# A change to a kernel

A Trainium2 kernel in raw Bass. Each change is traced through the code before it is run; then its result is given, and at the end why.

## The inputs

From the reference program:

~~~python
D_MODEL = 1024
BATCH = 1
SEQ = 128
DEPTH = 1
DEC_BATCH = 1
DEC_SEQ = 512
PAST_LEN = 128
GRID_W = 64
N_HEADS_M = 8
HEAD_DIM_M = 128
D_MLSTM = N_HEADS_M * HEAD_DIM_M
CHUNK = 64
POOL_WINDOWS = (2, 4, 8, 16)
N_POOL_GROUPS = 4
POOL_GROUP_DIM = 128
D_POOL = N_POOL_GROUPS * POOL_GROUP_DIM
N_EXPERT_GROUPS = 4
EXPERTS_PER_GROUP = 4
N_EXPERTS = N_EXPERT_GROUPS * EXPERTS_PER_GROUP
D_EXPERT = 512
TOP_K_IN_GROUP = 2
IN_SPLITS = (D_MLSTM, D_MLSTM, D_MLSTM, D_MLSTM, 4 * N_HEADS_M, D_POOL, D_MODEL, D_MODEL)
D_IN = 4 * D_MLSTM + 4 * N_HEADS_M + D_POOL + 2 * D_MODEL
GATE_OFFSET = 4 * D_MLSTM
EPS = 1e-6
NEG = -1e30
kernel_name = "hybrid_mlstm_pool_hiermoe_diffusion_step"
~~~

The reference program's inputs, by name, type and shape:

~~~text
x_prompt: float32 [1, 128, 1024]
x_sample: float32 [1, 512, 1024]
state_C: float32 [1, 1, 2, 8, 128, 128]
state_n: float32 [1, 1, 2, 8, 128]
state_m: float32 [1, 1, 2, 8]
c: float32 [1, 1024]
c_ctx: float32 [1024]
w_mod: float32 [1, 1024, 6144]
b_mod: float32 [1, 6144]
g_norm1: float32 [1, 1024]
w_in: float32 [1, 1024, 6688]
b_in: float32 [1, 6688]
gn_gain: float32 [1, 1024]
w_pool_grp: float32 [1, 4, 128, 128]
pool_scale: float32 [1, 512]
w_proj_a: float32 [1, 1024, 1024]
w_proj_b: float32 [1, 512, 1024]
w_out: float32 [1, 1024, 1024]
g_norm2: float32 [1, 1024]
w_router_grp: float32 [1, 1024, 4]
b_router_grp: float32 [1, 4]
w_router_exp: float32 [1, 1024, 4, 4]
b_router_exp: float32 [1, 4, 4]
w_exp_gate: float32 [1, 16, 1024, 512]
w_exp_up: float32 [1, 16, 1024, 512]
w_exp_down: float32 [1, 16, 512, 1024]
g_final: float32 [1024]
~~~

## The kernel

This version passes the check below. Parts that the changes do not touch are left out, as marked.

~~~python
import concourse.bass as bass
from concourse import mybir
from contextlib import ExitStack
import numpy as np
F32 = mybir.dt.float32
F32R = mybir.dt.float32r
I32 = mybir.dt.int32
BF16 = mybir.dt.bfloat16
ALU = mybir.AluOpType
ACT = mybir.ActivationFunctionType
AX = mybir.AxisListType.X
P = 128
D = 1024
KT = D // P
TC, TL = 128, 512
T = TC + TL
NT = T // P
# ... lines 18 to 30 left out
EG, EE = 4, 4
NE = EG * EE
DE = 512
FT = DE // P
SLOTS = 128
ROUNDS = -(-T // SLOTS)
ECH = 6
ERAW, ESPL = 6, 4
RCH = NE * ECH
# ... lines 40 to 54 left out
C_ID, C_ONE, C_FWD, C_BWD, C_STRICT, C_IOTA, C_NEGF, C_NEGB = (P * i for i in range(8))
# ... lines 56 to 67 left out
S_END = S_BR + 24
class Steps:
    def __init__(self, eng, sem):
        self.eng, self.sem, self.base, self.n = eng, sem, 0, 0
    def on(self, ins):
        ins.then_inc(self.sem, 1)
        self.n += 1
    def wait(self):
        self.eng.wait_ge(self.sem, self.base + self.n)
    def do(self, ins):
        self.on(ins)
        self.wait()
# ... lines 80 to 99 left out
def expert_at(p):
    return (p % EG) * EE + p // EG
# ... lines 102 to 105 left out
def layer_kernel(nc, x_d, small_d, wst_d, wg_d, wpool_d, st_d, rcnt_d,
                 wexp_d, xt_d, gf_d, bv_d, y_d, so_d, mo_d):
    ctx = ExitStack()
    with ctx:
        base = -(-nc.sbuf_base // 32) * 32
        ctx.enter_context(nc.sbuf_tensor("arena", [P, 207 * 256], F32))
        def at(name, kib, shape, dt=F32):
            return nc.alloc_sbuf_tensor_at(name, shape, dt, offset=base + int(kib * 1024))
        def sem(name):
            return ctx.enter_context(nc.semaphore(name))
        small = at("small", 0, [P, S_END])
# ... lines 117 to 121 left out
        ident, ones = cst[:, C_ID:C_ID + P], cst[:, C_ONE:C_ONE + P]
        iota = cst[:, C_IOTA:C_IOTA + P]
# ... lines 124 to 133 left out
        mlast = at("mlast", 7.125, [R16, 4])
        edge = at("edge", 7.15625, [R16, 2, 4])
# ... lines 136 to 142 stand in the diff
        hhi = at("hhi", 72, [P, KT, T], F32R)
        hlo = at("hlo", 92, [P, KT, T], F32R)
# ... lines 145 to 172 left out
        S = [at("S0", TMP, [P, NT, P]), at("S1", 67, [P, NT, P])]
# ... lines 174 to 194 left out
        s2 = at("s2", 140, [P, 2, D])
        tmpt = at("tmpt", 148, [P, D])
# ... lines 197 to 203 stand in the diff
        elo = wlo + olo
        onehot = at("onehot", 104, [P, 2, NT, P], F32R)
# ... lines 206 to 209 left out
        aTl = [at("aTl", 110, [P, FT, SLOTS], F32R)] * (NE - 1) + [at("aTl_last", 112, [P, FT, SLOTS],
                                                                    F32R)]
# ... lines 212 to 217 stand in the diff
        gfin = at("gfin", 16, [P, D])
        rowB = at("rowB", 52, [P, NT, D])
        sqf = at("sqf", 72, [P, D], BF16)
        RT = 148
        r5 = at("r5", RT + 0.5, [P, 12, NT])
        goh = at("goh", RT + 0.75, [P, NT, EG])
# ... lines 224 to 227 left out
        t4 = at("t4", RT + 1.5, [P, NT, EE])
        t5 = at("t5", RT + 1.625, [P, NT, EE])
        t16 = at("t16", RT + 1.75, [P, NT, EG, EE])
        am = at("am", RT + 2.125, [P, NT + 1, NE])
        t4e = at("t4e", RT + 3.5, [P, NT, EG])
        mab = at("mab", RT + 2.875, [P, 2, NT, NE])
        pay = at("pay", 204, [P, 2, NT, 2, NE], F32R)
        rkab = at("rkab", 205.25, [P, 2, NT, NE])
        rank = at("rank", 205.875, [P, 2, NT])
        wab = at("wab", 205.9375, [P, 2, NT])
# ... lines 238 to 242 left out
        h2scr = nc.dram_tensor("h2scr", (T, D), F32, kind="Internal").ap()
        yscr = nc.dram_tensor("yscr", (1 + 2 * T, D), F32, kind="Internal").ap()
        ps = ctx.enter_context(nc.psum_tensor("ps", [P, 8, 512], F32))
# ... lines 246 to 251 left out
        d_const, d_st_wp, d_pool, d_xr, d_ms, d_row, d_ga, d_tail = (
            sem(n) for n in ("d_const", "d_st_wp", "d_pool", "d_xr", "d_ms", "d_row", "d_ga",
                             "d_tail"))
        d_xg, d_h2 = ([sem(f"{n}{s}") for s in range(2)] for n in ("d_xg", "d_h2"))
        d_sc = sem("d_sc")
        d_gb = [sem(f"d_gb{t}") for t in range(NT)]
        d_x = [sem(f"d_x{k}") for k in range(KT // 2)]
        raw_full = [sem(f"raw_full{s}") for s in range(NRAW)]
        raw_free = [sem(f"raw_free{s}") for s in range(NRAW)]
        hi_ready = sem("hi_ready")
        blk_ready, pair_free = sem("blk_ready"), [sem(f"pair_free{s}") for s in range(4)]
        o_hi, o_lo, s_sqh = sem("o_hi"), sem("o_lo"), sem("s_sqh")
        s_csil, s_sq, s_ssq, s_rstd, s_hn, s_hhi, s_hlo = (sem(n) for n in (
            "s_csil", "s_sq", "s_ssq", "s_rstd", "s_hn", "s_hhi", "s_hlo"))
        d_wg, s_gain = sem("d_wg"), sem("s_gain")
        s_wgh, s_wgl, s_gps, s_gate, s_lsg, s_grow, s_gtok = (sem(n) for n in (
            "s_wgh", "s_wgl", "s_gps", "s_gate", "s_lsg", "s_grow", "s_gtok"))
        s_init, s_mrow, s_modT = sem("s_init"), sem("s_mrow"), sem("s_modT")
        d_vb, d_rows = sem("d_vb"), sem("d_rows")
        d_nm, d_wib = [sem(f"d_nm{s}") for s in range(2)], sem("d_wib")
        q_ready, q_free, q_used, m_done, s_mT, v_ready, v_free, o_ready, o_free, s_gT = (
            sem(n) for n in ("q_ready", "q_free", "q_used", "m_done", "s_mT",
                             "v_ready", "v_free", "o_ready", "o_free", "s_gT"))
        s_mask, s_dc, s_cs, s_exp, s_qd, s_sc, s_sev, s_p, s_pv, pv_free, st_free, s_den = (
            sem(n) for n in ("s_mask", "s_dc", "s_cs", "s_exp", "s_qd", "s_sc", "s_sev", "s_p", "s_pv",
                             "pv_free", "st_free", "s_den"))
        s_o, s_hd, s_yh, s_yl = (sem(n) for n in ("s_o", "s_hd", "s_yh", "s_yl"))
        s_pool, s_ybh, s_mg, s_mgh, s_mgl, s_mst = (sem(n) for n in (
# ... lines 280 to 288 stand in the diff
            sem(n) for n in ("e_hi", "e_lo", "e_mm", "e_th", "e_act", "e_part", "e_aTp", "e_aTh",
                             "e_aTl", "e_xT", "e_xgh", "e_xgl", "e_y"))
# ... lines 291 to 296 stand in the diff
        E_U, E_PL, E_B, E_A, E_OUT = 2, 28, 34, 42, 50
        E_TH = [6, 7] + list(range(8, 24, 2)) + list(range(24, 28)) + [32, 33]
# ... lines 299 to 302 left out
            eng.wait_ge(pair_free[e % 4], e // 4 + 2)
        def gate_at(f):
# ... lines 305 to 312 stand in the diff
            for k in range(0, KT, 2):
                sp.dma_start(xT[:, k:k + 2, :], x_d[:, k:k + 2, :]).then_inc(d_x[k // 2], 16)
            sp.dma_start(wgr[:, :, :], wg_d).then_inc(d_wg, 16)
            for s in range(NRAW):
# ... lines 317 to 322 stand in the diff
                if c == AT_G + 4:
                    sp.wait_ge(blk_ready, E_U + 2)
                sp.dma_start(raw[s][:, :], wst_d[c, :, :]).then_inc(raw_full[s], 16)
                if c == m2_at(0) + 1:
                    sp.dma_start(vb[:, :], bv_d.partition_broadcast(P)).then_inc(d_vb, 16)
            sp.wait_ge(s_mgl, KT)
            sp.dma_start(xr[:, :, :], xt_d).then_inc(d_xr, 16)
            sp.wait_ge(d_ms, 16)
            def broadcast_row(dst, v, c):
                row = modscr[v * 2 * KT + c * KT:v * 2 * KT + (c + 1) * KT, :]
                return sp.dma_start(dst, row.rearrange("k p -> (k p)").partition_broadcast(P))
            for v, dst in ((0, g1), (1, g2), (2, s2)):
                for c in range(2):
                    broadcast_row(dst[:, c, :], v, c).then_inc(d_row, 16)
            last_round = sp.alloc_register("sp_rounds")
            sp.reg_mov(last_round, 1)
            with sp.Fori(0, last_round) as r:
                for i in range(RCH):
                    s = i % ERAW
                    if i < NRAW:
# ... lines 343 to 349 stand in the diff
                        sp.wait_ge(t_sq, NT + 1)
                    elif i == ERAW:
# ... lines 352 to 370 stand in the diff
            sp.wait_ge(s_out, 16 * NT)
            sp.wait_ge(s_sto, 32)
        @block.gpsimd
        def _(gp):
# ... lines 375 to 379 left out
            def load_maxima(h):
                if h >= 2:
                    gp.wait_ge(s_mask, 2 * h - 2)
                gp.dma_start(nm[h % 2][:, :, :], negscr.rearrange("(d h) t -> h d t", h=H)[h, :, :]
                             .partition_broadcast(P)).then_inc(d_nm[h % 2], 16)
            def load_inter(h):
                if h:
                    gp.wait_ge(s_qd, h)
                gp.dma_start(wib[:, :, :], wiscr.rearrange("(d h) t -> h d t", h=H)[h, :, :]
                             .partition_broadcast(P)).then_inc(d_wib, 16)
# ... lines 390 to 404 left out
            gp.dma_start(rcnt[:, :, :], rcnt_d).then_inc(d_pool, 16)
            gp.wait_ge(pv_free, H * NT)
            gp.wait_ge(d_pool, 16)
            for g, w in enumerate(WIN):
# ... lines 409 to 441 left out
                st.do(gp.tensor_tensor(ul, mean_l, ul, ALU.subtract))
# ... lines 443 to 451 left out
                st.do(gp.tensor_tensor(U[:, g, 0:TC], CP[1 - src][:, 0:TC], U[:, g, 0:TC],
# ... lines 453 to 471 stand in the diff
                    ap=slot_rows[:, 0, e:e + 1], axis=0)).then_inc(d_xg[p % 2], 16)
            def scatter(r, p):
# ... lines 474 to 479 stand in the diff
                gp.indirect_dma_start(yscr, bass.IndirectOffsetOnAxis(
                    ap=slot_rows[:, 1, e:e + 1], axis=0), yb[p % 2][:, :], None).then_inc(d_sc, 16)
# ... lines 482 to 488 stand in the diff
                        gp.wait_ge(s_idx, 2 * r + 2)
                    if p + 3 < NE:
                        gather(r, p + 3)
                    if p:
                        scatter(r, p - 1)
                    if p == 13:
                        gp.dma_start(rowA[:, :, :], yscr[1:1 + T, :].rearrange(
                            "(t p) d -> p t d", p=P)).then_inc(d_ga, 16)
                scatter(r, NE - 1)
                gp.wait_ge(d_sc, r * (16 * NE) + 16 * NE)
                gp.sem_inc(y_sent, 1)
                gp.wait_ge(s_cnt, 1)
                gp.reg_load(last_round, rounds_i[0:1, 0:1])
        @block.scalar
        def _(act):
            for s in range(4):
                act.sem_inc(pair_free[s], 2 if s < E_U else 1)
            act.sem_inc(q_free, 3)
            st = Steps(act, a_steps)
            def split_hi(c, dst):
                act.wait_ge(raw_full[raw_slot(c)], (raw_use(c) + 1) * 16)
                act.activation(dst[:, :], raw[raw_slot(c)][:, :], ACT.Copy).then_inc(hi_ready, 1)
# ... lines 511 to 520 left out
            act.activation(wgh[:, :, :], wgr[:, :, :], ACT.Copy).then_inc(s_wgh, 1)
# ... lines 522 to 525 left out
            for i in range(4):
# ... lines 527 to 529 left out
                act.activation(mrow1[:, i % 2, :], ps[:, 4, :], ACT.Copy).then_inc(s_mrow, 1)
                act.wait_ge(s_gain, i + 1)
                for k in (2 * i, 2 * i + 1):
# ... lines 533 to 537 left out
                    act.activation(hhi[:, k, :], hn[:, k, :], ACT.Copy).then_inc(s_hhi, 1)
# ... lines 539 to 553 left out
            def mod_row2(i):
# ... lines 555 to 557 left out
                act.activation(mrow[:, :], ps[:, 6, :], ACT.Copy).then_inc(s_mrow, 1)
# ... lines 559 to 626 left out
            def final_state(h):
                act.wait_ge(s_pv, 6 * h + 6)
                act.activation(stC[:, :, h, :], ps[:, ST_BANK, 0:2 * V1].rearrange(
                    "p (d n) -> p d n", n=V1), ACT.Copy).then_inc(st_free, 1)
# ... lines 631 to 697 left out
            for j in range(N_A + 2):
# ... lines 699 to 705 left out
                for k in ks:
                    act.wait_ge(s_mg, k + 1)
                    act.activation(mgh[:, k, :], TH[:, gate_at(k), :], ACT.Copy).then_inc(s_mgh, 1)
# ... lines 709 to 719 left out
            def token_store(t):
                act.wait_ge(t_h2, 2 * t + (4 if t == NT - 1 else 2))
                act.dma_start(h2scr[t * P:(t + 1) * P, :], ht[t % 2][:, :]).then_inc(d_h2[t % 2], 16)
            def token_T(t):
# ... lines 724 to 728 left out
                act.activation(h2T[t % 2][:, :, :], ps[:, 6:8, :].rearrange("p b (k n) -> p (b k) n", n=P),
                               ACT.Copy).then_inc(t_ht, 1)
# ... lines 731 to 755 left out
            for b in range(2):
                act.wait_ge(t_tp, NT + b)
                act.activation(h2T[0][:, 4 * b:4 * b + 4, :], ps[:, 6 + b, :].rearrange(
                    "p (k n) -> p k n", n=P), ACT.Copy).then_inc(t_ht, 1)
            token_store(NT - 1)
            act.wait_ge(t_mm, NT + 1)
            act.sem_inc(e_mm, ESPL)
            act.sem_inc(e_y, 1)
            act.sem_inc(f_a, NT)
            last_round = act.alloc_register("act_rounds")
            act.reg_mov(last_round, 1)
            with act.Fori(0, last_round) as r:
                def expert_hi(i):
                    s = i % ERAW
                    act.wait_ge(e_full[s], (r * (RCH // ERAW) + i // ERAW + 1) * 16)
# ... lines 771 to 777 stand in the diff
                    act.wait_ge(e_mm, r * RCH + gate_up_at(p) + 2 + ESPL)
                    act.activation(th[:, :], ps[:, 2 * (p % 2), :], ACT.Tanh, scale=0.5)\
                       .then_inc(e_th, 1)
                def inner_hi(p):
                    act.wait_ge(e_aTp, r * NE + p + 1)
                    act.activation(aTh[p][:, :, :].rearrange("p f n -> p (f n)"), ps[:, 2 * (p % 2), :],
                                   ACT.Copy).then_inc(e_aTh, 1)
                def rows_out(p):
                    act.wait_ge(e_mm, r * RCH + down_at(p) + 2 + ESPL)
                    act.wait_ge(y_sent, r * NE + p + 1)
                    act.activation(yb[p % 2][:, :].rearrange("p (a n) -> p a n", a=2), ps[:, 4:6, :],
                                   ACT.Copy).then_inc(e_y, 1)
                def scale_rows(ts):
# ... lines 791 to 803 stand in the diff
                    c = gate_up_at(p) + 4
                    expert_hi(c)
# ... lines 806 to 813 left out
                    if 0 < p < NE - 1:
                        tokens_hi(p + 1)
# ... lines 816 to 821 stand in the diff
                inner_hi(NE - 1)
                rows_out(NE - 2)
                scale_rows(range(2, NT))
                rows_out(NE - 1)
                act.wait_ge(s_cnt, 1)
                act.reg_load(last_round, rounds_i[0:1, 0:1])
            act.preload_act_table_set(LN_EXP)
            for t in range(NT):
                act.wait_ge(f_y, 2 * t + 2)
                act.activation(sqf[:, :], xr[:, t, :], ACT.Square,
# ... lines 832 to 835 left out
        def _(dve):
            st = Steps(dve, v_steps)
            def split_lo(c, hi, lo):
                s = raw_slot(c)
                dve.wait_ge(hi_ready, split_no(c))
                dve.tensor_tensor(lo[:, :], raw[s][:, :], f32(hi[:, :]), ALU.subtract)\
                   .then_inc(raw_free[s], 1)
            def by(ap, shape):
                return ap.broadcast_to(shape)
            dve.sem_inc(v_free, 6)
# ... lines 846 to 968 left out
            dve.sem_inc(s_mst, 1)
# ... lines 970 to 976 left out
            def mask_maxima(h):
# ... lines 978 to 980 left out
                for d in range(2):
                    neg = cst[:, (C_NEGF, C_NEGB)[d]:(C_NEGF, C_NEGB)[d] + P]
                    dve.tensor_tensor(nmd[:, d, :].rearrange("p (t n) -> p t n", n=P),
                                      nm[h % 2][:, d, :].rearrange("p (t n) -> p t n", n=P),
                                      by(neg.unsqueeze(1), [P, NT, P]), ALU.add).then_inc(s_mask, 1)
# ... lines 986 to 994 left out
            def chunk_states(h):
                dve.wait_ge(s_dc, h + 1)
                st.wait()
                for x in range(3):
                    for d in range(2):
                        t = x if d == 0 else 2 - x
                        prev = cs[h % 2][:, d, x - 1, :] if x else stC[:, d, h, :]
                        ins = dve.scalar_tensor_tensor(
# ... lines 1003 to 1010 left out
            def products(h):
                dve.wait_ge(s_sev, 3 * h + 3)
                for d in range(2):
                    dve.wait_ge(s_exp, 2 * h + d + 1)
                    ins = dve.tensor_tensor(DG[h % 2][d][:, :, :], DG[h % 2][d][:, :, :],
# ... lines 1016 to 1043 left out
            def gate_lo(f):
# ... lines 1045 to 1049 left out
                dve.tensor_tensor(owl[:, o:o + D], raw[raw_slot(c)][:, o:o + D], f32(owh[:, o:o + D]),
                                  ALU.subtract).then_inc(raw_free[raw_slot(c)] if f % 2 else o_lo, 1)
# ... lines 1052 to 1094 left out
            def pooled_lo():
                for g in range(NG):
                    dve.wait_ge(s_ybh, g + 1)
                    dve.scalar_tensor_tensor(halves(ybl[:, g, :]), pair(E_PL + g),
                                             col[:, P_S + g:P_S + g + 1], halves(f32(ybh[:, g, :])),
                                             ALU.mult, ALU.subtract).then_inc(pair_free[(E_PL + g) % 4], 1)
# ... lines 1101 to 1108 left out
            for k in range(KT):
                dve.wait_ge(s_yh, k + 1)
                dve.scalar_tensor_tensor(hlo[:, k, :], Y[:, k, :], half_gn[:, k:k + 1],
                                         f32(hhi[:, k, :]), ALU.mult, ALU.subtract).then_inc(s_yl, 1)
# ... lines 1113 to 1119 left out
            for k in range(KT):
# ... lines 1121 to 1129 left out
                if k % 2 == 1:
# ... lines 1131 to 1133 left out
                    for kk in (k - 1, k):
                        dve.wait_ge(s_mgh, kk + 1)
                        dve.tensor_tensor(mgl[:, kk, :], TH[:, gate_at(kk), :], f32(mgh[:, kk, :]),
                                          ALU.subtract).then_inc(s_mgl, 1)
# ... lines 1138 to 1141 left out
            def two(ap):
                return ap.rearrange("p (a n) -> p a n", a=2)
            def residual(t):
# ... lines 1145 to 1151 left out
                dve.tensor_tensor(xr[:, t, :], xr[:, t, :], tmpt[:, :], ALU.add).then_inc(t_xr, 1)
            def modulate(t):
                c = min(t, 1)
                dve.wait_ge(t_rs, t + 1)
                if t >= 2:
                    dve.wait_ge(t_tp, t - 1)
                    dve.wait_ge(d_h2[t % 2], 16 * (t // 2))
# ... lines 1159 to 1189 left out
            dve.wait_ge(d_h2[last % 2], 16 * (last // 2))
# ... lines 1191 to 1201 left out
            gm, se, v1, v2, ed, pw, wa, wb = (r5[:, i, :] for i in range(8))
            def over(ap, n):
                return by(ap.unsqueeze(2), [P, NT, n])
# ... lines 1205 to 1214 left out
            gl = lg[:, :, 0:EG]
            st.do(dve.tensor_reduce(gm, gl, AX, ALU.max))
            first_max(goh[:, :, :], gl, gm)
            le = lg[:, :, EG:].rearrange("p t (g e) -> p t g e", g=EG)
            gb = by(goh[:, :, :].unsqueeze(3), [P, NT, EG, EE])
# ... lines 1220 to 1222 left out
            st.do(dve.tensor_reduce(v1, les[:, :, :], AX, ALU.max))
            first_max(o1[:, :, :], les[:, :, :], v1)
            st.do(dve.scalar_tensor_tensor(les[:, :, :], o1[:, :, :], NEG, les[:, :, :],
                                           ALU.mult, ALU.add))
            st.do(dve.tensor_reduce(v2, les[:, :, :], AX, ALU.max))
            first_max(o2[:, :, :], les[:, :, :], v2)
# ... lines 1229 to 1237 stand in the diff
                st.on(dve.tensor_tensor(mab[:, x, :, :].rearrange("p t (g e) -> p t g e", g=EG),
                                        by(oa[:, x, :, :].unsqueeze(2), [P, NT, EG, EE]), gb, ALU.mult))
            st.wait()
            four = [P, 2, NT, NE]
            def payload(x):
                rows = cst[:, C_TOK + 2 * NT * x:C_TOK + 2 * NT * (x + 1)].rearrange("p (t v) -> p t v", v=2)
# ... lines 1244 to 1250 stand in the diff
            st.do(dve.tensor_reduce(thr[:, 5:6], ps[:, 1, NT * NE:NT * NE + NE], AX, ALU.max))
            st.on(dve.tensor_scalar(thr[:, 0:5], cst[:, C_THR:C_THR + ROUNDS], thr[:, 5:6], None,
                                    ALU.is_lt))
            st.do(dve.tensor_reduce(rank[:, :, :], rkab[:, :, :, :], AX, ALU.add))
# ... lines 1255 to 1261 stand in the diff
            last_round = dve.alloc_register("dve_rounds")
            dve.reg_mov(last_round, 1)
            with dve.Fori(0, last_round) as r:
                def small(ins, k):
                    ins.then_inc(v_item, 1)
                    dve.wait_ge(v_item, r * ROUND_STEPS + k)
                def expert_lo(i):
                    s = i % ERAW
                    dve.wait_ge(e_hi, r * RCH + i + 1)
                    dve.tensor_tensor(elo[i % ESPL][:, :], eraw[s][:, :], f32(ehi[i % ESPL][:, :]),
                                      ALU.subtract).then_inc(e_free[s], 1)
                def tokens_lo(p):
# ... lines 1274 to 1276 left out
                    dve.tensor_tensor(lo, ps[:, 6:8, :], f32(hi), ALU.subtract).then_inc(e_xgl, 1)
# ... lines 1278 to 1281 left out
                def inner_up(p):
                    dve.wait_ge(e_part, r * NE + p + 1)
                    dve.wait_ge(e_mm, r * RCH + gate_up_at(p) + 4 + ESPL)
                    dve.tensor_tensor(act_[:, :], act_[:, :], ps[:, 2 * (p % 2) + 1, :], ALU.mult)\
                       .then_inc(e_act, 1)
                def inner_lo(p):
                    dve.wait_ge(e_aTh, r * NE + p + 1)
                    dve.tensor_tensor(aTl[p][:, :, :].rearrange("p f n -> p (f n)"),
# ... lines 1290 to 1295 stand in the diff
                    small(dve.scalar_tensor_tensor(pw, r5[:, 9, :], 1.0, se, ALU.add, ALU.mult), 2)
                    small(dve.reciprocal(wa, pw), 3)
                    small(dve.tensor_scalar(wa, wa, 0.5, None, ALU.mult), 4)
                    small(dve.tensor_tensor(wb, wa, r5[:, 9, :], ALU.mult), 5)
                    dve.tensor_tensor(t5[:, :, :], o1[:, :, :], over(wa, EE), ALU.mult).then_inc(v_item, 1)
                    small(dve.tensor_tensor(les[:, :, :], o2[:, :, :], over(wb, EE), ALU.mult), 7)
                    small(dve.tensor_tensor(t5[:, :, :], t5[:, :, :], les[:, :, :], ALU.add), 8)
                    w8 = t16[:, :, :, :].rearrange("p t g e -> p (t g e)")[:, 0:2 * NT * EE].rearrange(
                        "p (x t e) -> p x t e", x=2, e=EE)
                    small(dve.tensor_tensor(w8, oa[:, :, :, :], by(t5[:, :, :].unsqueeze(1),
                                                                   [P, 2, NT, EE]), ALU.mult), 9)
                    dve.tensor_reduce(wab[:, :, :], w8, AX, ALU.add).then_inc(s_wab, 1)
                dve.wait_ge(e_mm, r * RCH + ESPL)
                wide = [P, NT, P]
                def choice(x):
                    dve.tensor_tensor(onehot[:, x, :, :], by(iota.unsqueeze(1), wide),
                                      by(rank[:, x, :].unsqueeze(2), wide), ALU.is_equal)\
                       .then_inc(s_oh, 1)
                def first_lo(b):
                    dve.wait_ge(e_xgh, r * (NE + 1) + b + 1)
                    ks = slice(4 * b, 4 * b + 4)
                    dve.tensor_tensor(xgl[0][:, ks, :], ps[:, 6 + b, :].rearrange("p (k n) -> p k n", n=P),
                                      f32(xgh[0][:, ks, :]), ALU.subtract).then_inc(e_xgl, 1)
                slots = slot_rows[:, :, :].rearrange("p v (g e) -> p (v g) e", e=EE)
                found = [ps[:, 4 + i, 0:2 * NE].rearrange("p (n e) -> p n e", e=EE) for i in range(2)]
# ... lines 1321 to 1331 stand in the diff
                first_lo(1)
                expert_lo(2)
                expert_lo(3)
                for p in range(NE):
# ... lines 1336 to 1348 left out
                    if 0 < p < NE - 1:
                        expert_lo(c + 4)
# ... lines 1351 to 1356 stand in the diff
                dve.wait_ge(s_round, r + 1)
# ... lines 1358 to 1364 stand in the diff
                dve.tensor_tensor(rowA[:, t, :], rowA[:, t, :], gate2[:, c, :], ALU.mult)\
                   .then_inc(f_b, 1)
            def base_add(t):
                dve.wait_ge(f_b, t + 1)
# ... lines 1369 to 1379 stand in the diff
                                         ALU.mult, ALU.mult).then_inc(f_out, 1)
            base(0)
# ... lines 1382 to 1392 left out
        def _(pe):
            def mm(out, lhsT, rhs, start, stop):
                return nc.tensor.matmul(out, lhsT, rhs, start=start, stop=stop)
# ... lines 1396 to 1486 left out
            pe.sem_inc(q_used, 1)
            pe.sem_inc(blk_ready, E_U)
# ... lines 1489 to 1504 left out
            for j in range(1, N_QK):
# ... lines 1506 to 1512 left out
                pe.sem_inc(q_used, 1)
# ... lines 1514 to 1537 left out
            for c in range(N_V):
                for t in range(NT):
# ... lines 1540 to 1546 left out
                    if c == 0 and t == 4:
                        pe.wait_ge(s_mst, 1)
                        nc.tensor.transpose(ps[0:64, 6, 0:P], mst[:, :, :, :].rearrange(
                            "p v c k -> p (v c k)"), ident).then_inc(s_mT, 1)
# ... lines 1551 to 1765 left out
            for b in range(2):
                pe.wait_ge(t_h2, 2 * last + 3 + b)
                for k in range(4 * b, 4 * b + 4):
                    ins = nc.tensor.transpose(ps[:, 6 + b, (k % 4) * P:(k % 4 + 1) * P],
                                              ht[last % 2][:, k * P:(k + 1) * P], ident)
                ins.then_inc(t_tp, 1)
            router_bias(last)
            for b in range(2):
                pe.wait_ge(t_ht, NT + b)
                for k in range(4 * b, 4 * b + 4):
                    ins = mm(ps[:, 0, last * (EG + NE):NT * (EG + NE)], h2T[0][:, k, :], wr[:, k, :], False,
# ... lines 1777 to 1788 stand in the diff
            pe.reg_mov(last_round, 1)
            with pe.Fori(0, last_round) as r:
                def chunk(i):
                    s = i % ERAW
                    pe.wait_ge(e_free[s], r * (RCH // ERAW) + i // ERAW + 2)
                    return ehi[i % ESPL], elo[i % ESPL]
                def tokens_T(p):
# ... lines 1796 to 1799 left out
                    for k in range(KT):
                        last = nc.tensor.transpose(ps[:, 6 + k // 4, (k % 4) * P:(k % 4 + 1) * P],
# ... lines 1802 to 1807 stand in the diff
                            pe.wait_ge(e_xgl, r * (NE + 1) + (p + 2 if p else c + 1))
# ... lines 1809 to 1816 left out
                def inner_T(p):
                    pe.wait_ge(e_act, r * NE + p + 1)
                    for f in range(FT):
                        last = nc.tensor.transpose(ps[:, 2 * (p % 2), f * P:(f + 1) * P],
                                                   act_[:, f * P:(f + 1) * P], ident)
                    last.then_inc(e_aTp, 1)
                def down(p, between=None):
                    pe.wait_ge(e_aTl, r * NE + p + 1)
                    pe.wait_ge(e_y, r * NE + p + 1)
# ... lines 1826 to 1835 left out
                        if between is not None and c == 0:
                            between(p + 1)
# ... lines 1838 to 1849 stand in the diff
                for p in range(NE):
                    half(p, 0)
                    if p:
# ... lines 1853 to 1858 stand in the diff
                        down(p - 1)
                down(NE - 2, inner_T)
# ... lines 1861 to 1866 stand in the diff
    c[:, C_ID:C_ID + P] = r == q
    c[:, C_ONE:C_ONE + P] = 1
# ... lines 1869 to 1875 left out
    c[:, C_THR:C_THR + ROUNDS] = np.arange(ROUNDS) * SLOTS
# ... lines 1877 to 1890 left out
def _layout(i):
# ... lines 1892 to 1924 left out
    st = np.concatenate([i["state_C"][0, 0], i["state_n"][0, 0][..., None]], -1)
# ... lines 1926 to 1934 left out
    small = np.zeros((P, S_END), np.float32)
# ... lines 1936 to 1966 left out
~~~

## The check

Each version is built for the chip and then run in the instruction-level simulator with its race detector on. The run must end, and the outputs must be finite and agree with the reference within bounds. A version can fail by a data race, a semaphore race, a deadlock, NaN or inf, wrong values, a read of memory that it has not written, or a refusal by the build. The simulator fills memory that was never written with NaN and refuses most reads of bytes that still belong to an earlier tile.

## Change 1, to the kernel above

~~~diff
--- before.py
+++ after.py
@@ -136,7 +136,6 @@
         rounds_i = at("rounds_i", 7.1875, [1, 1], I32)
         ss2 = at("ss2", 7.21875, [P, NT])
         ssb = at("ssb", 7.59375, [P, 1])
-        row_0 = at("row_0", 7.625, [P, 1], I32)
         raw = [at(f"raw{s}", 8 + 8 * s, [P, CH]) for s in range(NRAW)]
         whi = [at(f"whi{s}", 40 + 16 * s, [P, CH], F32R) for s in range(2)]
         wlo = [at(f"wlo{s}", 48 + 16 * s, [P, CH], F32R) for s in range(2)]
@@ -197,7 +196,7 @@
         xr = at("xr", 152, [P, NT, D])
         g1 = at("g1", 172, [P, 2, D])
         sqj = at("sqj", 180, [P, D], BF16)
-        trial = at("trial", 36, [P, D])
+        zeros = at("zeros", 36, [P, D])
         h2T = [at(f"h2T{i}", (202.75, 32)[i], [P, KT, P]) for i in range(2)]
         eraw = raw + [at(f"eraw{s}", 172 + 8 * s, [P, CH]) for s in range(2)]
         ehi = whi + ohi
@@ -212,6 +211,7 @@
         xgh = [at(f"xgh{s}", 112 + 4 * s, [P, KT, SLOTS], F32R) for s in range(2)]
         xgl = [at(f"xgl{s}", 120 + 4 * s, [P, KT, SLOTS], F32R) for s in range(2)]
         rowA = at("rowA", 128, [P, NT, D])
+        oh_last, oh_T = at("oh_last", 196, [P, NT, P]), at("oh_T", 200, [P, NT, P])
         yb = [at(f"yb{s}", 188 + 4 * s, [P, D]) for s in range(2)]
         xg = [at(f"xg{s}", 196 + 4 * s, [P, D]) for s in range(2)]
         gate2 = at("gate2", 8, [P, 2, D])
@@ -280,9 +280,8 @@
             "s_pool", "s_ybh", "s_mg", "s_mgh", "s_mgl", "s_mst"))
         t_mm, t_ev, t_xr, t_sq, t_rs, t_h2, t_tp, t_ht, t_lg = (sem(n) for n in (
             "t_mm", "t_ev", "t_xr", "t_sq", "t_rs", "t_h2", "t_tp", "t_ht", "t_lg"))
-        s_ex, s_lg, s_am, s_rk, s_cnt, s_oh, s_tab, s_idx, s_round, s_wab = (sem(n) for n in (
-            "s_ex", "s_lg", "s_am", "s_rk", "s_cnt", "s_oh", "s_tab", "s_idx", "s_round",
-            "s_wab"))
+        s_lg, s_am_ex, s_cnt, s_oh, s_rk_tab, s_idx, s_round, s_wab = (sem(n) for n in (
+            "s_lg", "s_am_ex", "s_cnt", "s_oh", "s_rk_tab", "s_idx", "s_round", "s_wab"))
         e_full = [sem(f"e_full{s}") for s in range(ERAW)]
         e_free = [sem(f"e_free{s}") for s in range(ERAW)]
         e_hi, e_lo, e_mm, e_th, e_act, e_part, e_aTp, e_aTh, e_aTl, e_xT, e_xgh, e_xgl, e_y = (
@@ -291,6 +290,7 @@
         f_a, f_b, f_c, f_y, f_sq, f_rs, f_out, s_out, s_sum1 = (sem(n) for n in (
             "f_a", "f_b", "f_c", "f_y", "f_sq", "f_rs", "f_out", "s_out", "s_sum1"))
         s_sto, p_go, v_go, y_sent = (sem(n) for n in ("s_sto", "pool_go", "dve_go", "y_sent"))
+        g_sent, f_ps = sem("g_sent"), sem("f_ps")
         a_steps, v_steps, g_steps = sem("act_steps"), sem("dve_steps"), sem("pool_steps")
         v_item = sem("dve_item_steps")
         block = ctx.enter_context(nc.Block())
@@ -305,8 +305,8 @@
             return (f + KT) % (2 * KT)
         VAL_BANK, ST_BANK = [(6, 7, 4, 5, 6)] * (H - 1) + [(0, 1, 2, 3, 6)], 7
         CHAIN = ((1, 2, 3), (4, 3, 2))
-        ROUND_STEPS = 9
-        TILE_BANK = (4, 6, 0, 2, 4)
+        ROUND_STEPS = 10
+        TILE_BANK, TAIL_BANK = (4, 6, 0, 2, 4), (0, 2, 6, 4, 0)
         @block.sync
         def _(sp):
             sp.dma_start(small[:, :], small_d).then_inc(d_const, 16)
@@ -317,6 +317,9 @@
                 sp.sem_inc(raw_free[s], 1)
             for s in range(ERAW):
                 sp.sem_inc(e_free[s], 1)
+            sp.sem_inc(d_tail, 16)
+            for t in range(NT):
+                sp.sem_inc(d_gb[t], 16)
             for c in range(N_DENSE):
                 s = raw_slot(c)
                 sp.wait_ge(raw_free[s], raw_use(c) + 1)
@@ -343,7 +346,7 @@
                         sp.wait_ge(raw_free[i], raw_uses(i) + 1)
                         if i == 3:
                             sp.wait_ge(t_lg, NT - 1)
-                            sp.wait_ge(d_pool, 48)
+                            sp.wait_ge(d_pool, 32)
                     elif i == NRAW:
                         sp.wait_ge(t_mm, NT + 1)
                         sp.wait_ge(t_ev, NT + 1)
@@ -352,19 +355,21 @@
                         for b in range(2):
                             sp.wait_ge(d_xg[b], 16)
                     sp.wait_ge(e_free[s], r * (RCH // ERAW) + i // ERAW + 1)
+                    if i == 0:
+                        sp.wait_ge(d_tail, r * 48 + 16)
                     sp.dma_start(eraw[s][:, :], wexp_d[i, :, :]).then_inc(e_full[s], 16)
+                for c in range(2):
+                    sp.wait_ge(e_free[c], (r + 1) * (RCH // ERAW) + 1)
+                    if c == 0:
+                        for v in range(2):
+                            broadcast_row(gate2[:, v, :], 3, v).then_inc(d_tail, 16)
+                sp.dma_start(gfin[:, :], gf_d.partition_broadcast(P)).then_inc(d_tail, 16)
+                sp.wait_ge(d_sc, r * (16 * NE) + 16 * (NE - 1))
+                for t in range(NT):
+                    sp.dma_start(rowB[:, t, :], yscr[1 + T + t * P:1 + T + (t + 1) * P, :])\
+                      .then_inc(d_gb[t], 16)
                 sp.wait_ge(s_cnt, 1)
                 sp.reg_load(last_round, rounds_i[0:1, 0:1])
-            rounds = sp.value_load(rounds_i[0:1, 0:1], min_val=1, max_val=ROUNDS)
-            for c in range(2):
-                sp.wait_ge(e_free[c], rounds * (RCH // ERAW) + 1)
-            for c in range(2):
-                broadcast_row(gate2[:, c, :], 3, c).then_inc(d_tail, 16)
-            sp.dma_start(gfin[:, :], gf_d.partition_broadcast(P)).then_inc(d_tail, 16)
-            sp.wait_ge(d_sc, rounds * (16 * NE))
-            for t in range(NT):
-                sp.dma_start(rowB[:, t, :], yscr[1 + T + t * P:1 + T + (t + 1) * P, :])\
-                  .then_inc(d_gb[t], 16)
             for t in range(NT):
                 sp.wait_ge(f_out, t + 1)
                 sp.dma_start(y_d[t, :, :], xr[:, t, :]).then_inc(s_out, 16)
@@ -453,19 +458,17 @@
                                        ALU.subtract))
             gp.dma_start(wpool[:, :, :], wpool_d).then_inc(d_st_wp, 16)
             gp.sem_inc(s_pool, 1)
-            st.do(gp.memset(row_0[:, :], 0))
             gp.wait_ge(raw_free[3], raw_uses(3) + 1)
-            gp.wait_ge(d_h2[0], 16)
-            for i in range(2):
-                gp.indirect_dma_start(trial[:, :], None, h2scr[0:P, :], bass.IndirectOffsetOnAxis(
-                    ap=row_0[:, 0:1], axis=0)).then_inc(d_pool, 16)
-                gp.wait_ge(d_pool, 16 * (i + 2))
+            st.do(gp.memset(zeros[:, :], 0.0))
+            gp.dma_start(yscr[1 + T:1 + 2 * T, :].rearrange("(t p) d -> p t d", p=P),
+                         zeros[:, :].unsqueeze(1).broadcast_to([P, NT, D])).then_inc(d_pool, 16)
+            gp.wait_ge(d_pool, 32)
             last_round = gp.alloc_register("pool_rounds")
             gp.reg_mov(last_round, 1)
             for s in range(2):
                 gp.wait_ge(d_h2[s], 16 * ((NT + 1 - s) // 2))
             def gather(r, p):
-                gp.wait_ge(e_xT, r * (NE + 1) + (p + 2 if p > 1 else p + 1))
+                gp.wait_ge(e_xT, r * (NE + 2) + (p + 2 if p > 1 else 2))
                 gp.sem_inc(p_go, 1)
                 e = expert_at(p)
                 gp.indirect_dma_start(xg[p % 2][:, :], None, h2scr, bass.IndirectOffsetOnAxis(
@@ -474,6 +477,9 @@
                 if p:
                     gp.wait_ge(d_sc, r * (16 * NE) + 16 * p)
                     gp.sem_inc(y_sent, 1)
+                if p == NE - 1:
+                    for t in range(NT):
+                        gp.wait_ge(d_gb[t], (r + 2) * 16)
                 gp.wait_ge(e_y, r * NE + p + 2)
                 gp.sem_inc(p_go, 1)
                 e = expert_at(p)
@@ -482,7 +488,9 @@
             gp.sem_inc(y_sent, 2)
             with gp.Fori(0, last_round) as r:
                 gp.wait_ge(s_idx, 2 * r + 1)
-                for p in range(3):
+                gather(r, 0)
+                gp.sem_inc(g_sent, 1)
+                for p in range(1, 3):
                     gather(r, p)
                 for p in range(NE):
                     if p == 1:
@@ -771,7 +779,7 @@
                     act.wait_ge(e_mm, r * RCH + i + 1)
                     act.activation(ehi[i % ESPL][:, :], eraw[s][:, :], ACT.Copy).then_inc(e_hi, 1)
                 def tokens_hi(p):
-                    act.wait_ge(e_xT, r * (NE + 1) + p + 4)
+                    act.wait_ge(e_xT, r * (NE + 2) + p + 4)
                     act.activation(xgh[p % 2][:, :, :].rearrange("p (b k) n -> p b (k n)", b=2),
                                    ps[:, 6:8, :], ACT.Copy).then_inc(e_xgh, 1)
                 def tanh_gate(p):
@@ -791,13 +799,15 @@
                     for t in ts:
                         act.activation(rowA[:, t, :], rowA[:, t, :], ACT.Copy,
                                        scale=wab[:, 0, t:t + 1]).then_inc(f_a, 1)
+                for t in range(NT):
+                    act.wait_ge(d_gb[t], (r + 1) * 16)
                 for i in range(4):
                     expert_hi(i)
-                act.wait_ge(s_ex, 2)
+                act.wait_ge(s_am_ex, 3)
                 act.activation(t4e[:, :, :], t4[:, :, :], ACT.Exp).then_inc(s_lg, 1)
                 act.activation(r5[:, 9, :], r5[:, 4, :], ACT.Exp).then_inc(s_lg, 1)
                 for b in range(2):
-                    act.wait_ge(e_xT, r * (NE + 1) + b + 3)
+                    act.wait_ge(e_xT, r * (NE + 2) + b + 3)
                     act.activation(xgh[0][:, 4 * b:4 * b + 4, :], ps[:, 6 + b, :].rearrange(
                         "p (k n) -> p k n", n=P), ACT.Copy).then_inc(e_xgh, 1)
                 for p in range(NE):
@@ -816,6 +826,9 @@
                         expert_hi(c + 4)
                         expert_hi(c + 5)
                         rows_out(p - 1)
+                act.wait_ge(e_xT, (r + 1) * (NE + 2) + 2)
+                act.activation(oh_T[:, 0:4, :], ps[:, 6, :].rearrange("p (t n) -> p t n", n=P), ACT.Copy)
+                act.activation(oh_T[:, 4, :], ps[:, 7, 0:P], ACT.Copy)
                 act.wait_ge(s_wab, r + 1)
                 act.wait_ge(d_ga, r * 16 + 16)
                 scale_rows(range(2))
@@ -1229,9 +1242,9 @@
             st.do(dve.tensor_tensor(les[:, :, :], o1[:, :, :], o2[:, :, :], ALU.add))
             am4 = am[:, 0:NT, :].rearrange("p t (g e) -> p t g e", g=EG)
             dve.tensor_tensor(am4, by(les[:, :, :].unsqueeze(2), [P, NT, EG, EE]), gb, ALU.mult)\
-               .then_inc(s_am, 1)
-            dve.tensor_tensor(t4[:, :, :], gl, over(gm, EG), ALU.subtract).then_inc(s_ex, 1)
-            dve.tensor_tensor(ed, v2, v1, ALU.subtract).then_inc(s_ex, 1)
+               .then_inc(s_am_ex, 1)
+            dve.tensor_tensor(t4[:, :, :], gl, over(gm, EG), ALU.subtract).then_inc(s_am_ex, 1)
+            dve.tensor_tensor(ed, v2, v1, ALU.subtract).then_inc(s_am_ex, 1)
             weigh_first(oa[:, 0, :, :], les[:, :, :])
             st.do(dve.tensor_tensor(oa[:, 1, :, :], les[:, :, :], oa[:, 0, :, :], ALU.subtract))
             for x in range(2):
@@ -1244,7 +1257,7 @@
                 shape = [P, NT, 2, NE]
                 return dve.tensor_tensor(pay[:, x, :, :, :], by(mab[:, x, :, :].unsqueeze(2), shape),
                                          by(rows.unsqueeze(3), shape), ALU.mult)
-            dve.wait_ge(s_rk, 1)
+            dve.wait_ge(s_rk_tab, 1)
             rk = ps[:, 1, 0:NT * NE].rearrange("p (t n) -> p t n", t=NT)
             st.on(dve.tensor_tensor(rkab[:, :, :, :], mab[:, :, :, :], by(rk.unsqueeze(1), four),
                                     ALU.mult))
@@ -1255,7 +1268,7 @@
             st.on(dve.tensor_reduce(thr[:, 6:7], thr[:, 0:5], AX, ALU.add))
             st.do(payload(0))
             dve.tensor_copy(rounds_i[0:1, 0:1], thr[0:1, 6:7]).then_inc(s_cnt, 1)
-            dve.wait_ge(s_ex, 2)
+            dve.wait_ge(s_am_ex, 3)
             for s in range(2):
                 dve.wait_ge(d_h2[s], 16 * ((NT + 1 - s) // 2))
             dve.wait_ge(t_tp, NT + 1)
@@ -1290,6 +1303,14 @@
                                       ps[:, 2 * (p % 2), :],
                                       f32(aTh[p][:, :, :]).rearrange("p f n -> p (f n)"),
                                       ALU.subtract).then_inc(e_aTl, 1)
+                def last_choice():
+                    e = expert_at(NE - 1)
+                    small(dve.scalar_tensor_tensor(r5[:, 10, :], rank[:, 1, :], 1.0, mab[:, 1, :, e],
+                                                   ALU.add, ALU.mult), 10)
+                    dve.wait_ge(e_xT, r * (NE + 2) + NE + 2)
+                    dve.scalar_tensor_tensor(oh_last[:, :, :], by(iota.unsqueeze(1), [P, NT, P]), 1.0,
+                                             by(r5[:, 10, :].unsqueeze(2), [P, NT, P]), ALU.add,
+                                             ALU.is_equal).then_inc(s_oh, 1)
                 def slot_weights():
                     dve.wait_ge(s_lg, r * 2 + 2)
                     small(dve.tensor_reduce(se, t4e[:, :, :], AX, ALU.add), 1)
@@ -1321,11 +1342,12 @@
                 choice(0)
                 payload(1).then_inc(s_oh, 1)
                 dve.wait_ge(y_sent, r * NE + 2)
-                dve.wait_ge(s_tab, 2 * r + 1)
+                dve.wait_ge(s_rk_tab, 2 * r + 2)
                 dve.tensor_copy(slots[:, :, 0:1], found[0][:, :, 0:1]).then_inc(s_idx, 1)
                 choice(1)
+                dve.wait_ge(g_sent, r + 1)
                 expert_lo(0)
-                dve.wait_ge(s_tab, 2 * r + 2)
+                dve.wait_ge(s_rk_tab, 2 * r + 3)
                 dve.tensor_copy(slots[:, :, 1:EE], found[1][:, :, 1:EE]).then_inc(s_idx, 1)
                 expert_lo(1)
                 first_lo(0)
@@ -1351,6 +1373,8 @@
                         expert_lo(c + 5)
                     if p == 1:
                         slot_weights()
+                    if p == NE - 2:
+                        last_choice()
                 inner_lo(NE - 1)
                 dve.tensor_scalar(rank[:, :, :], rank[:, :, :], -float(SLOTS), None, ALU.add)\
                    .then_inc(s_round, 1)
@@ -1358,7 +1382,7 @@
                 dve.sem_inc(v_go, 1)
                 dve.reg_load(last_round, rounds_i[0:1, 0:1])
             rounds = dve.value_load(rounds_i[0:1, 0:1], min_val=1, max_val=ROUNDS)
-            dve.wait_ge(d_tail, 16 * 3)
+            dve.wait_ge(d_tail, rounds * 48 + 16)
             def base(t):
                 c = min(t, 1)
                 dve.wait_ge(f_a, rounds * NT + t + 1)
@@ -1369,11 +1393,12 @@
                 dve.tensor_tensor(xr[:, t, :], xr[:, t, :], rowA[:, t, :], ALU.add).then_inc(f_c, 1)
             def combine(t):
                 c = min(t, 1)
-                dve.wait_ge(d_gb[t], 16)
-                dve.scalar_tensor_tensor(rowB[:, t, :], rowB[:, t, :], wab[:, 1, t:t + 1],
-                                         gate2[:, c, :], ALU.mult, ALU.mult).then_inc(f_y, 1)
+                b = TAIL_BANK[t]
+                dve.wait_ge(f_ps, t + 1)
+                dve.scalar_tensor_tensor(two(rowA[:, t, :]), ps[:, b:b + 2, :], wab[:, 1, t:t + 1],
+                                         two(gate2[:, c, :]), ALU.mult, ALU.mult).then_inc(f_y, 1)
                 dve.wait_ge(f_y, 2 * t + 1)
-                dve.tensor_tensor(xr[:, t, :], xr[:, t, :], rowB[:, t, :], ALU.add).then_inc(f_y, 1)
+                dve.tensor_tensor(xr[:, t, :], xr[:, t, :], rowA[:, t, :], ALU.add).then_inc(f_y, 1)
             def finish(t):
                 dve.wait_ge(f_rs, t + 1)
                 dve.scalar_tensor_tensor(xr[:, t, :], xr[:, t, :], ss2[:, t:t + 1], gfin[:, :],
@@ -1777,12 +1802,12 @@
                              k == KT - 1)
             ins.then_inc(t_lg, 1)
             keep_busy(5)
-            pe.wait_ge(s_am, 1)
+            pe.wait_ge(s_am_ex, 1)
             out = ps[:, 1, 0:(NT + 1) * NE].rearrange("p (t n) -> p t n", n=NE)
             mm(out, cst[:, C_STRICT:C_STRICT + P], am[:, :, :], True, False)
             for t in range(NT):
                 last = mm(out[:, t + 1:, :], ones, am[:, 0:NT - t, :], False, t == NT - 1)
-            last.then_inc(s_rk, 1)
+            last.then_inc(s_rk_tab, 1)
             pe.sem_inc(e_xT, 2)
             keep_busy(3)
             last_round = pe.alloc_register("pe_rounds")
@@ -1802,6 +1827,12 @@
                                                    xg[b][:, k * P:(k + 1) * P], ident)
                         if k == KT - 1 or p == 0 and k == 3:
                             last.then_inc(e_xT, 1)
+                def last_choice_T():
+                    pe.wait_ge(s_oh, r * 4 + 4)
+                    for t in range(NT):
+                        last = nc.tensor.transpose(ps[:, 6 + t // 4, t % 4 * P:(t % 4 + 1) * P],
+                                                   oh_last[:, t, :], ident)
+                    last.then_inc(e_xT, 1)
                 def half(p, u):
                     for c in range(2):
                         if u == 0:
@@ -1838,12 +1869,12 @@
                 pe.wait_ge(e_y, r * NE + 1)
                 for table in range(2):
                     for x in range(table + 1):
-                        pe.wait_ge(s_oh, r * 3 + 2 * x + 1)
+                        pe.wait_ge(s_oh, r * 4 + 2 * x + 1)
                         for t in range(NT):
                             last = mm(ps[:, 4 + table, 0:2 * NE], onehot[:, x, t, :],
                                       pay[:, x, t, :, :].rearrange("p v e -> p (v e)"),
                                       x == 0 and t == 0, x == table and t == NT - 1)
-                    last.then_inc(s_tab, 1)
+                    last.then_inc(s_rk_tab, 1)
                 keep_busy(4)
                 tokens_T(0)
                 keep_busy(2)
@@ -1853,6 +1884,8 @@
                         inner_T(p - 1)
                     else:
                         tokens_T(1)
+                    if p == NE - 1:
+                        last_choice_T()
                     half(p, 1)
                     if 0 < p < NE - 1:
                         tokens_T(p + 1)
@@ -1861,6 +1894,19 @@
                 down(NE - 1)
                 pe.wait_ge(s_cnt, 1)
                 pe.reg_load(last_round, rounds_i[0:1, 0:1])
+            rounds = pe.value_load(rounds_i[0:1, 0:1], min_val=1, max_val=ROUNDS)
+            for t in range(NT):
+                pe.wait_ge(d_gb[t], rounds * 16 + 16)
+                if t == NT - 1:
+                    pe.wait_ge(f_y, 1)
+                for a in range(2):
+                    mm(ps[:, TAIL_BANK[t] + a, :], ident, rowB[:, t, a * 512:(a + 1) * 512], True, False)
+                if t == 0:
+                    pe.wait_ge(e_y, rounds * NE + 1)
+                for a in range(2):
+                    last = mm(ps[:, TAIL_BANK[t] + a, :], oh_T[:, t, :],
+                              yb[(NE - 1) % 2][:, a * 512:(a + 1) * 512], False, True)
+                last.then_inc(f_ps, 1)
 def _constants():
     c = np.zeros((P, C_END), np.float32)
     r, q = np.arange(P)[:, None], np.arange(P)[None, :]
~~~

### Trace

**Step 1. The hunks in order.**
- `row_0` is gone. `trial` becomes `zeros` (36, 4 KiB). `oh_last` (196) and `oh_T` (200) are added, 2.5 KiB each, over `xg`.
- Semaphores: `s_am`/`s_ex` become `s_am_ex`, `s_rk`/`s_tab` become `s_rk_tab`; `g_sent` and `f_ps` are new.
- `ROUND_STEPS` is 10, and `TAIL_BANK` is new.
- SP: `d_tail` and `d_gb` start at 16, the `d_pool` wait is 32, and `gate2`, `gfin` and `rowB` are loaded inside the round.
- Pool: `yscr` rows 1+T to 2T are zeroed, gather counts use `NE + 2`, scatter 15 waits for `d_gb`, and `g_sent` follows gather 0.
- ACT: `d_gb` wait at round start, `e_xT` counts, copy of banks 6 and 7 into `oh_T`.
- DVE: merged semaphores, `last_choice`, wait on `g_sent`, `combine` reads PSUM into `rowA`.
- PE: merged semaphores, `last_choice_T`, `s_oh` in fours, tail matmuls.

**Step 2. Merged semaphores.** `s_am_ex` receives three increments, all from DVE in program order; PE waits for 1 (the `am` write), ACT and DVE for 3. `s_rk_tab` receives 1 from the rank matmuls, then 2 per round, all PE. The waits are 1, 2r+2 and 2r+3: round 0 gives 2 and 3, round 1 gives 4 and 5. Every increment belongs to one in-order engine, so no wait has two possible sources. The number of semaphores is unchanged.

**Step 3. `e_xT`.** PE adds 2 first. A round adds 2 for `tokens_T(0)`, 15 for the others and 1 for `last_choice_T`, which is 18 = NE+2. After `tokens_T(p)` the count is 18r+4+p. `tokens_hi(p)` waits for 18r+p+4, which agrees at p=1 and p=15. `gather(p)` with p=2 waits for 18r+4 (`tokens_T(0)` done), with p=15 for 17 (`tokens_T(13)` done). Gathers 0 and 1 wait for 18r+2, which in round 1 is 20, after `last_choice_T`. ACT's copy waits for 18(r+1)+2, the same point.

**Step 4. Does `oh_last` overwrite live `xg[0]`?** It covers 196 to 198.5. `last_choice` waits for 18r+18, which is `tokens_T(14)`, the last reader of `xg[0]`; the last gather into that buffer is 14. `oh_T` covers 200 to 202.5 in `xg[1]`, and ACT writes it after `last_choice_T`, which PE runs after `tokens_T(15)`. `pay` starts at 204. Could gather 1 of the next round overtake ACT's write? It needs `s_idx`, hence the tables, hence `pe.wait_ge(e_y, r * NE + 1)`. That count is reached by `rows_out(15)` of the former round, which ACT issues after the copies. The Trainium skill's page on PSUM calls ScalarE's queue strict FIFO, so the unsignalled copies are covered.

**Step 5. `last_choice` values.** `expert_at(15)` = 3·4+3 = 15. `r5[:, 10, :]` holds (rank+1)·mab for choice 1, and `iota + 1` is compared with it. A token without expert 15 gives 0, which never matches 1 to 128. An earlier round's token gives at most 0, a later one at least 129. Expert 15 is the highest of its group, so it can only be the second choice. The value is waited on by `small(..., 10)`: the former items make 9 (1 to 5, the plain increment as 6, then 7, 8, 9), so this is the tenth. `rank` is lowered only after the loop. `s_oh` receives choice 0, payload, choice 1 and last choice, so 4r+1, 4r+3 and 4r+4 are right.

**Step 6. Banks 6 and 7 for `last_choice_T`.** Tiles 0 to 3 go to bank 6, tile 4 to bank 7. Before it, `half(15, 0)` waits for `e_xgl` at 17r+17, so both readers of `tokens_T(15)` are done. ACT reads afterwards; the next PE writers are the next round's `tokens_T(0)` and tail tile 2, both behind the `e_y` wait. No cycle: DVE's part needs only `tokens_T(14)`, issued by PE in trip 13.

**Step 7. Is `rowB` loaded over live weights?** `rowB` spans 52 to 72, over `wlo[0]` (48–56), `whi[1]` (56–64) and `wlo[1]` (64–72), that is `elo[0]`, `ehi[1]`, `elo[1]`. From the PE order, chunks 88–91 are gate/up 15, 92–93 down 14 and 94–95 down 15. Down 15 uses slots 2 and 3. The last use of slots 0 and 1 is down 14. SP waits for `d_sc` at 256r+240, fifteen scatters, and scatter 14 follows `rows_out(14)`, which waits for down 14's `e_mm`. Down 15 can run beside the load on other bytes. In the next round ACT waits for `d_gb` at 16(r+1) before `expert_hi(0)`, and DVE follows `e_hi`. The exact places of `ohi`, `olo`, `aTh` and `th` are in omitted lines.

**Step 8. `yscr` ordering.** Scatter 15 waits for `d_gb[t]` at 16(r+2): 32 in round 0, the initial 16 plus the load. The SP loads need only `e_free` and scatter 14, so nothing waits in a circle. Each scatter waits for the full count of the former one, so 240 cannot be filled by a partial later DMA. The rows are all written: Pool zeroes them and waits for `d_pool` 32 (`rcnt` 16 plus 16).

**Step 9. `zeros`.** Pool waits for `raw_free[3]`, memsets with a self-wait, then issues the DMA. SP's fourth expert load waits for `d_pool` 32. `h2T[1]` ends at 36. The first write at 36–40 now runs earlier, since the `d_h2[0]` wait went; that wait guarded `h2scr`, which is no longer read there. The later gather still waits for `d_h2`. Any hidden alias at 36–40 cannot be judged.

**Step 10. `gate2` and `gfin`.** They cover slots 0 and 1. `e_free[c]` ≥ 16(r+1)+1 means all sixteen uses are over. The next round's first load waits for `d_tail` at 48r+16, and DVE finally waits for 48·rounds+16. These are full totals.

**Step 11. Pre-raised DMA semaphores.** The Trainium skill's DMA page says a DMA semaphore must be 0 at first DMA use. `sp.sem_inc(d_tail, 16)` and the five `d_gb` increments break that wording. Arithmetically each DMA still adds 16, and each wait is a multiple of 16 with one reachable source: the first `d_gb` load follows ACT's round-0 wait through the `rows_out` and scatter chain. Whether a check rejects the practice is not printed; this stays a residual risk.

**Step 12. Tail.** Tile 0 writes banks 0 and 1, whose last readers (expert 14) precede `e_aTl`, which down 14 awaited. The `e_y` wait at 16·rounds+1 precedes all later tiles and covers `yb[1]`, `oh_T` and banks 4 to 7. Tile 4 reuses 0 and 1 after `f_y` ≥ 1, the PSUM read of `combine(0)`. Each bank gets start=True with `ident`, then an accumulating matmul in the same bank. Lhs `oh_T[:, t, :]` is [slot, token] and `yb` is [slot, D], giving token rows. All operands are F32, with 512 columns per bank. `rowB` is finite, since `yscr` was zeroed or scattered. The banks of `keep_busy` are hidden.

**Step 13. `combine`.** One PSUM tensor input, `gate2` and the pointer scalar in SBUF, output SBUF: legal on VectorE. Shapes are [P, 2, 512] throughout. `rowA[t]` was last read by `base_add`, which DVE waits for with `dve.wait_ge(f_c, NT)` before `combine(0)`, and the following wait for `f_y` at 2t+1 orders the read of both `rowA` and `xr`. `g_sent` needs only `s_idx` 2r+1, raised before DVE waits, so it cannot hang.

**Step 14. Weighing.** No printed line fails. The riskiest new access is the `rowB` load over the split buffers, closed by `sp.wait_ge(d_sc, r * (16 * NE) + 16 * (NE - 1))`. What remains is the pre-raised DMA semaphores and hidden aliases. The forecast is a pass.

Verdict before the run: it passes the check (chance of passing: 82 in 100).

### Result

The version passed the check.

## Why change 1 passed

A near version failed with a data race:

~~~text
RaceCondition: Single-core race (core 0)
WRITE(xg0_171) without proper synchronization with prior op READ(xg0_171) which is PE instruction #3837, but this WRITE is only synchronized with PE instructions through #3836. The current op is SDMA packets on SWDGE queue 0 (qPoolDynamic) engines 0,1,2,3,4,5,6,7,8,9,10,11,12,13,14,15 (#24 on engine 0).
Prior Instruction I-8858 :  PE Matmult out=[dt.float32@ps_set+3584:[[4096, 128], [1, 128]]] in=[dt.float32@small_49_set:[[1440, 128], [1, 128]], dt.float32@xg0_171_set+512:[[1024, 128], [1, 128]]] start_tensor_calc=True stop_tensor_calc=True is_transpose=True tile_size=(128, 128) tile_position=(0, 0) 
[cut]
~~~

From that version to this one:

~~~diff
--- before.py
+++ after.py
@@ -319,4 +319,6 @@
                 sp.sem_inc(e_free[s], 1)
             sp.sem_inc(d_tail, 16)
+            for t in range(NT):
+                sp.sem_inc(d_gb[t], 16)
             for c in range(N_DENSE):
                 s = raw_slot(c)
@@ -467,5 +469,5 @@
                 gp.wait_ge(d_h2[s], 16 * ((NT + 1 - s) // 2))
             def gather(r, p):
-                gp.wait_ge(e_xT, r * (NE + 2) + max(p, 1) + (p > 0) + (p == 0))
+                gp.wait_ge(e_xT, r * (NE + 2) + (p + 2 if p > 1 else 2))
                 gp.sem_inc(p_go, 1)
                 e = expert_at(p)
@@ -478,5 +480,5 @@
                 if p == NE - 1:
                     for t in range(NT):
-                        gp.wait_ge(d_gb[t], (r + 1) * 16)
+                        gp.wait_ge(d_gb[t], (r + 2) * 16)
                 gp.wait_ge(e_y, r * NE + p + 2)
                 gp.sem_inc(p_go, 1)
@@ -798,4 +800,6 @@
                         act.activation(rowA[:, t, :], rowA[:, t, :], ACT.Copy,
                                        scale=wab[:, 0, t:t + 1]).then_inc(f_a, 1)
+                for t in range(NT):
+                    act.wait_ge(d_gb[t], (r + 1) * 16)
                 for i in range(4):
                     expert_hi(i)
@@ -833,6 +837,4 @@
                 scale_rows(range(2, NT))
                 rows_out(NE - 1)
-                for t in range(NT):
-                    act.wait_ge(d_gb[t], (r + 1) * 16)
                 act.wait_ge(s_cnt, 1)
                 act.reg_load(last_round, rounds_i[0:1, 0:1])
@@ -1895,5 +1897,5 @@
             rounds = pe.value_load(rounds_i[0:1, 0:1], min_val=1, max_val=ROUNDS)
             for t in range(NT):
-                pe.wait_ge(d_gb[t], rounds * 16)
+                pe.wait_ge(d_gb[t], rounds * 16 + 16)
                 if t == NT - 1:
                     pe.wait_ge(f_y, 1)
~~~

The easiest break is the reuse of `xg[p % 2]`. `gather(r, p)` overwrites the buffer that `tokens_T(p - 2)` read. PE raises `e_xT` by 2 first; `tokens_T(0)` adds 2, each later one adds 1, and `last_choice_T` adds 1. The count after `tokens_T(q)` is therefore 18r+4+q, so for p of 2 or more the wait must be 18r+p+2. The line `r * (NE + 2) + (p + 2 if p > 1 else 2)` gives exactly that.

The near version's `max(p, 1) + (p > 0) + (p == 0)` gives 2, 2, 3, 4, which is p+1 from p=2 on. For p=2 it stops at 3, raised at `p == 0 and k == 3`. The message fits: the WRITE to `xg0_171` is a Pool-queue DMA, ordered through #3836, while #3837 is a transpose that reads from offset 512 and writes PSUM offset 3584, which is k=4 in bank 7. The named pair is thus likely `gather(0, 2)` against the second half of `tokens_T(0)`. The deciding rule comes from the code's counts and the message: a buffer that PE reads may be overwritten by a Pool-queue DMA only after its last read is waited for. The moved and raised `d_gb` waits do not bear on that message.

The trace in hindsight. The forecast was right. Step 3 decided it: 18 increments a round, 18r+4 for gather 2 and 17 for gather 15 at r=0 all recount correctly, though the final step ranked the `rowB` load as riskier. Step 13 is false in "`g_sent` needs only `s_idx` 2r+1": `gather(r, 0)` before it also waits for `e_xT` at 18r+2. That count is already reached, by PE's initial 2 or by the former round's `last_choice_T`, so nothing hangs. The run settles for the simulator that pre-raised `d_tail` and `d_gb` are accepted and that no alias at 36 to 40 bites. It does not settle the DMA page's rule, "must be 0 at first DMA use", on a chip: not run. Step 7's chunk positions and step 12's `keep_busy` banks rested on left-out lines.

To carry over. When a change adds an increment to a semaphore that guards a two-buffer gather, recount the value after the last read of the buffer being overwritten, and compare it with the wait for the first reused buffer, here p=2.
